# A change to a kernel

A Trainium2 kernel in Tile. Each change is traced through the code before it is run; then its result is given, and at the end why.

## The inputs

From the reference program:

~~~python
D_MODEL = 1024
BATCH = 1
SEQ = 512
DEPTH = 1
CHUNK = 64
CONV_WIDTH = 31
CONV_DIM = D_MODEL
RWKV_DIM = D_MODEL
RWKV_HEAD = 64
RWKV_HEADS = RWKV_DIM // RWKV_HEAD
DECAY_LORA = 64
AAA_LORA = 64
GATE_LORA = 128
D_FF = 4 * D_MODEL
N_BRANCH = 2
RMS_EPS = 1e-6
LN_EPS = 1e-5
GN_EPS = 64e-5
RWKV_COLS = 3 * RWKV_DIM + DECAY_LORA + AAA_LORA + GATE_LORA
IN_COLS = 2 * CONV_DIM + RWKV_COLS + N_BRANCH * D_MODEL
kernel_name = 'hybrid_conformer_rwkv7_adaln_block'
_first_inputs = setup_inputs
_narrow_inputs = setup_inputs
~~~

The reference program's inputs, by name, type and shape:

~~~text
x: float32 [1, 512, 1024]
c: float32 [1, 1024]
w_ada: float32 [1, 1024, 6144]
b_ada: float32 [1, 6144]
g_norm1: float32 [1, 1024]
w_in: float32 [1, 1024, 7424]
conv_w: float32 [1, 31, 1024]
conv_b: float32 [1, 1024]
conv_ln_g: float32 [1, 1024]
conv_ln_b: float32 [1, 1024]
w_conv_pw: float32 [1, 1024, 1024]
b_conv_pw: float32 [1, 1024]
rwkv_mix: float32 [1, 3328]
rwkv_w0: float32 [1, 1024]
rwkv_w2: float32 [1, 64, 1024]
rwkv_a0: float32 [1, 1024]
rwkv_a2: float32 [1, 64, 1024]
rwkv_g2: float32 [1, 128, 1024]
rwkv_k_k: float32 [1, 1024]
rwkv_k_a: float32 [1, 1024]
rwkv_r_k: float32 [1, 16, 64]
rwkv_gn_g: float32 [1, 1024]
rwkv_gn_b: float32 [1, 1024]
w_rwkv_o: float32 [1, 1024, 1024]
w_out: float32 [1, 1024, 1024]
g_norm2: float32 [1, 1024]
w_ff1: float32 [1, 1024, 4096]
w_ff2: float32 [1, 4096, 1024]
g_final: float32 [1024]
~~~

## The kernel

This version passes the check below. Parts that the changes do not touch are left out, as marked.

~~~python
from contextlib import ExitStack, contextmanager
import concourse.bass as bass
import concourse.tile as tile
from concourse import mybir
from concourse._compat import with_exitstack
F32 = mybir.dt.float32
F32R = mybir.dt.float32r
AF = mybir.ActivationFunctionType
ALU = mybir.AluOpType
AX = mybir.AxisListType
PSUM = bass.MemoryType.PSUM
P = 128
T = 512
D = 1024
KC = 8
C = 64
NCH = 8
TAPS = 31
WINDOWS = ("cccckk|rrgg", "vvcccckk|rrgg", "vvcccckk|rrgg", "vvggggg|ggggg")
STAGE, BELOW, STEPS = 4, 10, 2
OFF = 5
EARLY = 2
PAD = TAPS - 1
KAPPA = 0.6065306597126334
VEC = {}
_n = 0
for _name, _w in (
    ("c", 8), ("b_ada", 48), ("g_norm1", 8), ("conv_b", 8), ("ln_g", 8), ("ln_b", 8), ("b_pw", 8),
    ("mix", 26), ("w0", 8), ("a0", 8), ("k_k", 8), ("k_a", 8), ("r_k", 8), ("gn_g", 8), ("gn_b", 8),
    ("g_norm2", 8), ("g_final", 8), ("conv_w", 8 * TAPS),
):
    VEC[_name] = (_n, _w)
    _n += _w
NVEC = _n
CST = {}
# ... lines 36 to 39 left out
NCST = _n
@with_exitstack
def tile_block(ctx: ExitStack, tc: tile.TileContext, xT, vec, cst, x0, w_ada, w_in, w2a2, g2w,
               w_pw, w_o, w_out, w_ff1, w_ff2, out):
    nc = tc.nc
    sb = ctx.enter_context(tc.tile_pool(name="sb", bufs=1))
    pools = {}
    ps = ctx.enter_context(tc.tile_pool(name="ps", bufs=1, space=PSUM))
    dve, act, pool, pe = nc.vector, nc.scalar, nc.gpsimd, nc.tensor
    cnt = [0]
    def nm(s):
        cnt[0] += 1
        return f"{s}{cnt[0]}"
    @contextmanager
    def forward(section, g=0, shift=True):
        off = FORWARD[section][g]
        if not off:
            yield
            return
        with tc.high_priority(offset=off):
            a = tc.cur_priority
            yield
            n = tc.cur_priority - a
        if shift:
            tc.cur_priority += n
    A2 = {"BK", "Pt", "s4", "X", "tm", "TT", "kk", "w2t"}
    def t2k(shape=(P, T), dt=F32, tag="t2k", bufs=9):
        home = sb if tag == "t2k" else pools["A2" if tag in A2 else "A"]
        return home.tile(list(shape), dt, name=nm(tag), tag=tag, bufs=bufs)
    def b8(dt=F32, shape=(P, 4, T)):
        return sb.tile(list(shape), dt, name=nm("b8"), tag="b8", bufs=4)
    def g8(dt=F32, shape=(P, 4, T)):
        return pools["B"].tile(list(shape), dt, name=nm("g8"), tag="g8", bufs=8)
    def psum(tag, bufs, shape=(P, T), name=None):
        return ps.tile(list(shape), F32, name=nm(name or tag), tag=tag, bufs=bufs)
    def pmisc(shape=(P, T), name="misc"):
        return psum("misc", 2, shape, name)
    vt = sb.tile([P, NVEC], F32, name="vt")
    ct = sb.tile([P, NCST - P], F32, name="ct")
    def V(name, j=0, w=1):
        o = VEC[name][0] + j
        return vt[:, o:o + w]
    def K(name):
        o, w = CST[name]
        return ct[:, o:o + w]
    ident, gmask, blk32 = (K(n) for n in ("ident", "gmask", "blk32"))
    ones = sb.tile([P, P], F32, name="ones")
    pool.memset(ones, 1.0)
    cmask = sb.tile([P, T], F32, name="cmask")
# ... lines 89 to 91 left out
    cols = sb.tile([P, 136], F32, name="cols")
# ... lines 93 to 99 left out
    for i, e in enumerate((1e-6, 1e-5, 64e-5)):
        pool.memset(eps[:, i:i + 1], e)
    def weighted_sum(dst, terms, split=None):
        so_far, n = psum("acc", 1), len(terms)
        def add(i0, i1):
            for i in range(i0, i1):
                row, col = terms[i]
                if i == 0:
                    dve.tensor_scalar(so_far, row, col, None, ALU.mult)
                else:
                    dve.scalar_tensor_tensor(dst if i == n - 1 else so_far, row, col, so_far, ALU.mult, ALU.add)
        add(0, split or n)
        return lambda: add(split, n)
    def weighted_steps(dst, terms, base):
        so_far, n = psum("acc", 1), len(terms)
        for i, (row, col) in enumerate(terms):
            dve.scalar_tensor_tensor(dst if i == n - 1 else so_far, row, col, so_far if i else base, ALU.mult, ALU.add)
            yield 1
    def ada_sum(m, half, pieces, alloc):
        c0 = m * D + half * 512
        acc = sb.tile([P, 512], F32, name=nm("asum"), tag="asum", bufs=2)
        kc, rows = 0, []
        for n in pieces:
            wa = alloc(n)
            nc.sync.dma_start(wa, w_ada[kc * P:(kc + n) * P, c0:c0 + 512].rearrange("(k p) c -> p k c", p=P))
            rows += [(wa[:, i, :], csil[:, kc + i:kc + i + 1]) for i in range(n)]
            kc += n
        weighted_sum(acc, rows)
        return acc
    def ada_col(m, sums):
        pc = pmisc((P, 8))
        for half in range(2):
            for j in range(4):
                o = pc[:, half * 4 + j:half * 4 + j + 1]
                pe.matmul(o, sums[half][:, j * P:(j + 1) * P], ones[:, 0:1], start=True, stop=True)
        dve.tensor_tensor(ada[:, m * 8:m * 8 + 8], pc, V("b_ada", m * 8, 8), ALU.add)
    def rms_sum(src, ssum, kc):
        if kc == 0:
            act.activation(ssum, src, AF.Square)
        else:
            sq = sb.tile([P, T], F32, name=nm("nsq"), tag="nsq", bufs=2)
            act.activation(sq, src, AF.Square)
            dve.tensor_tensor(ssum, ssum, sq, ALU.add)
    def bcast_rows(dst, rows):
        for q in range(4):
            pe.matmul(dst[:, q * P:(q + 1) * P], e4[:, q, :], rows, start=True, stop=True)
    def rms_rows(pq, sq, start, stop):
        for q in range(4):
            pe.matmul(pq[32 * q:32 * q + 32, :], ones[:, 0:32], sq[:, q * P:(q + 1) * P], start=start, stop=stop,
                      tile_position=(0, 32 * q))
    def rms_finish(ssum, ei):
        pq = pmisc((P, P))
        rms_rows(pq, ssum, True, True)
        return rms_tail(pq, ei)
    def rms_tail(pq, ei):
        rt = sb.tile([P, P], F32, name=nm("nrm"), tag="nrm", bufs=1)
        act.activation(rt, pq, AF.Sqrt, scale=1.0 / D, bias=eps[:, ei:ei + 1])
        dve.reciprocal(rt, rt)
        pr = pmisc((P, T), "rmsb")
        bcast_rows(pr, rt)
        return pr
    def pair(al=None):
        t = [(al or b8)(F32R) for _ in range(2)]
        return lambda kc: t[kc // 4][:, kc % 4, :]
    last, last_low, dense_log = [None], [None], []
    def wload(src, r0, c0, own=None):
        raw = sb.tile([P, KC, P], F32, name=nm("raw"), tag="raw", bufs=2)
        nc.sync.dma_start(raw, src[r0:r0 + D, c0:c0 + P].rearrange("(k p) c -> p k c", p=P))
        wH, wL = ((own or sb).tile([P, KC, P], F32R, name=nm(n), tag="e" + n if own else n, bufs=2) for n in ("wH", "wL"))
        act.copy(wH, raw)
        last_low[0] = pool.tensor_tensor(wL, raw, wH, ALU.subtract)
        return wH, wL, raw
    def wmul(w, aH, aL):
        wH, wL, raw = w
        acc, steps = psum("mm", 3), []
        for kc in range(KC):
            steps.append(pe.matmul(acc, wH[:, kc, :], aH(kc), start=kc == 0, stop=False))
            steps.append(pe.matmul(acc, wH[:, kc, :], aL(kc), start=False, stop=False))
            steps.append(pe.matmul(acc, wL[:, kc, :], aH(kc), start=False, stop=kc == KC - 1))
        last[0] = steps[-1]
        dense_log.append(steps)
        return acc
    def dense(src, r0, c0, aH, aL):
        return wmul(wload(src, r0, c0), aH, aL)
    def after_dense():
        return tc.issue_after(last[0].ins)
    @contextmanager
    def amid(n, d=-1):
        with forward("amid", shift=False), tc.issue_after(dense_log[d][n].ins):
            yield
    def shift_mul(raw, col, eng):
        with tc.issue_after(last_low[0].ins):
            eng.tensor_tensor(raw, raw, col.unsqueeze(2).to_broadcast([P, KC, P]), ALU.mult)
        return raw
    def chunk_sum(raw):
        red = t2k((P, P))
        dve.reduce_sum(red, raw.rearrange("p k c -> p c k"), AX.X)
        return red
    def shift_col(dst, raw, col, eng):
        red = chunk_sum(shift_mul(raw, col, eng))
        with after_dense():
            pe.matmul(dst, red, ones[:, 0:1], start=True, stop=True)
    def w_in_block(c0):
        return dense(w_in, 0, c0, hH, hL)
    def shifted(acc, dst, j):
        act.activation(dst, acc, AF.Copy, scale=mix1[:, j:j + 1])
        dve.scalar_tensor_tensor(dst[:, 1:T], acc[:, 0:T - 1], V("mix", j), dst[:, 1:T], ALU.mult, ALU.add)
    stM = ExitStack()
    mid = stM.enter_context(tc.tile_pool(name="mid", bufs=1))
    st0 = ExitStack()
    start = st0.enter_context(tc.tile_pool(name="start", bufs=1))
    order = ExitStack()
    order.enter_context(tc.manual_schedule())
    xt = [start.tile([P, 4, T], F32, name=nm("xb"), tag="xb", bufs=2) for i in range(2)]
# ... lines 214 to 220 left out
    def wa_load(m, half, pieces, homes=()):
        c0, kc, r = m * D + half * 512, 0, []
        for n in pieces:
            wa = homes[kc // 4][:, kc % 4:kc % 4 + n] if homes else start.tile([P, n, 512], F32, name=nm("wa"), tag="wa", bufs=5)
            nc.sync.dma_start(wa, w_ada[kc * P:(kc + n) * P, c0:c0 + 512].rearrange("(k p) c -> p k c", p=P))
            r += [wa[:, i, :] for i in range(n)]
            kc += n
        return r
    def wa_sum(acc, rows, kcs):
        for kc in kcs:
            dve.scalar_tensor_tensor(acc, rows[kc], csil[:, kc:kc + 1], acc, ALU.mult, ALU.add)
    def wa_acc():
        return sb.tile([P, 512], F32, name=nm("asum"), tag="asum", bufs=2)
    def wa_cols(pc, w, col):
        for j in range(4):
            pe.matmul(pc[:, j:j + 1], w[:, j * P:(j + 1) * P], col, start=True, stop=True)
    def warm(n):
        t = psum("ch", 1)
        for i in range(n):
            pe.matmul(t[:, 0:P], ones, cmask[:, 0:P], start=True, stop=True)
    gal = lambda dt: start.tile([P, 4, T], dt, name=nm("g8"), tag="g8", bufs=4)
    gH, gL = pair(gal), pair(gal)
    early = [D, 0, D + P, P]
    ew = [tuple((sb if n < 2 and i < 2 else start).tile([P, KC, P], dt, name=nm("ew"), tag=tag if n < 2 and i < 2 else "e" + tag,
# ... lines 245 to 248 left out
    def early_load(half):
        for (wH, wL, raw), c0 in zip(ew, early):
            nc.sync.dma_start(raw[:, half * 4:half * 4 + 4], w_in[half * 512:half * 512 + 512, c0:c0 + P].rearrange("(k p) c -> p k c", p=P))
    def early_high(i, half):
        k = slice(half * 4, half * 4 + 4)
        act.copy(ew[i][0][:, k], ew[i][2][:, k])
    def early_low(i, half, eng):
        wH, wL, raw = ew[i]
        k = slice(half * 4, half * 4 + 4)
        eng.tensor_tensor(wL[:, k], raw[:, k], wH[:, k], ALU.subtract)
    def early_mul(i, kcs):
        (wH, wL, raw), acc = ew[i], eacc_p[i]
        for kc in kcs:
            pe.matmul(acc, wH[:, kc, :], gH(kc), start=kc == 0, stop=False)
            pe.matmul(acc, wL[:, kc, :], gH(kc), start=False, stop=False)
            last[0] = pe.matmul(acc, wH[:, kc, :], gL(kc), start=False, stop=kc == KC - 1)
    def early_rows(kc):
        for i in range(4):
            early_mul(i, (kc,))
    def scale(half, pcs):
        b, o = slice(8 + half * 4, 12 + half * 4), slice(half * 4, half * 4 + 4)
        for i, pc in enumerate(pcs):
            dve.tensor_tensor(ada[:, b], pc, ada[:, b] if i else V("b_ada", 8 + half * 4, 4), ALU.add)
        dve.scalar_tensor_tensor(G1[:, o], ada[:, b], 1.0, V("g_norm1", half * 4, 4), ALU.add, ALU.mult)
    def scaled_high(kc):
        act.activation(gH(kc), x0f(kc), AF.Copy, scale=G1[:, kc:kc + 1])
    def scaled_low(kc):
        dve.scalar_tensor_tensor(gL(kc), x0f(kc), G1[:, kc:kc + 1], gH(kc), ALU.mult, ALU.subtract)
    def normed(kc):
        pool.tensor_tensor(x0f(kc), x0f(kc), rs, ALU.mult)
    pq = pmisc((P, P))
    for kc in range(KC):
        sq = sb.tile([P, T], F32, name=nm("nsq"), tag="nsq", bufs=2)
# ... lines 282 to 343 left out
    blk = start.tile([P, P], F32, name="blk")
# ... lines 345 to 347 left out
    for i in range(4):
# ... lines 349 to 352 left out
        if i % 2:
            zp[i // 2] = mid.tile([P, PAD + T], F32, name=nm("z"), tag="z", bufs=3)
# ... lines 355 to 368 left out
    def h_row(kc):
        t = t2k()
        if kc % 2:
            act.activation(t, x0f(kc), AF.Identity, scale=G1[:, kc:kc + 1], bias=ada[:, kc:kc + 1])
        else:
            dve.tensor_scalar(t, x0f(kc), G1[:, kc:kc + 1], ada[:, kc:kc + 1], ALU.mult, ALU.add)
        rows.append(t)
    def low_rank_mul(i, kc):
        acc, (wH, wL, raw) = lacc[i], lw[i]
        pe.matmul(acc, wH[:, kc, :], hH(kc), start=kc == 0, stop=False)
        pe.matmul(acc, wL[:, kc, :], hH(kc), start=False, stop=False)
        last[0] = pe.matmul(acc, wH[:, kc, :], hL(kc), start=False, stop=kc == KC - 1)
# ... lines 381 to 395 left out
    blkr = mid.tile([P, P], F32R, name="blkr")
    act.copy(blkr, blk)
    xwa = t2k()
    sgx = mid.tile([P, T], F32, name="sgx")
    shifted(lacc[0], xwa, 24)
    act.activation(xwa[0:64, :], xwa[0:64, :], AF.Tanh)
    XW, XA = (mid.tile([P, T], F32R, name=n) for n in ("XW", "XA"))
# ... lines 403 to 413 left out
    csum = mid.tile([P, T], F32, name="csum")
    dram = ctx.enter_context(tc.tile_pool(name="dram", bufs=1, space=bass.MemoryType.DRAM))
    conv_d = [dram.tile([P, T], F32, name=f"conv{j}", tag=f"conv{j}") for j in range(KC)]
    queue, ready, zs = [], {}, [None] * KC
    anchor = [None]
    def pin(i):
        return tc.keep_in_program_order(i)
    def block(c0, done):
        wH, wL, raw = wload(w_in, 0, c0)
        acc = psum("mm", 3)
        for kc in range(KC):
            for n, (a_, b_) in enumerate(((wH, hH), (wH, hL), (wL, hH))):
                end = kc == KC - 1 and n == 2
                pin(pe.matmul(acc, a_[:, kc, :], b_(kc), start=kc == n == 0, stop=end))
                if end:
                    done(acc)
                yield
    def fill(n):
        while n and queue:
            name, gen = queue[0]
            if next(gen, gen) is gen:
                ready[name] = True
                queue.pop(0)
            else:
                n -= 1
    def need(name):
        while name not in ready:
            fill(1)
    def conv_in(p):
        sz = []
        def gate(acc):
            sz.append(t2k(tag="cv", bufs=2))
            act.activation(sz[0], acc, AF.Sigmoid)
        def times(acc):
            z = mid.tile([P, PAD + T], F32, name=nm("z"), tag="z", bufs=3)
            pool.memset(z[:, 0:PAD], 0.0)
            dve.tensor_tensor(z[:, PAD:], acc, sz[0], ALU.mult)
            set_z(p, z)
        return [((p, "b"), block(D + p * P, gate)), ((p, "z"), block(p * P, times))]
    def set_z(p, z):
        def taps():
            base = t2k(tag="co", bufs=2)
            w = lambda j: V("conv_w", p * TAPS + j)
            act.activation(base, z[:, 0:T], AF.Identity, scale=w(0), bias=V("conv_b", p))
            for j in range(1, OFF):
                t = sb.tile([P, T], F32, name=nm("nsq"), tag="nsq", bufs=2)
                act.activation(t, z[:, j:j + T], AF.Copy, scale=w(j))
                pool.tensor_tensor(base, base, t, ALU.add)
            yield 0
            o = csum if p == 0 else t2k(tag="co", bufs=2)
            yield from weighted_steps(o, [(z[:, j:j + T], w(j)) for j in range(OFF, TAPS)], base)
            nc.sync.dma_start(conv_d[p], o)
            if p:
                pool.tensor_tensor(csum, csum, o, ALU.add)
        taps_left.append(taps())
        next(taps_left[-1])
    taps_left = []
    def tap(n=1):
        for _ in range(n):
            while taps_left:
                if anchor[0] is None:
                    got = next(taps_left[0], 0)
                else:
                    with tc.issue_after(anchor[0]):
                        got = next(taps_left[0], 0)
                if got != 0:
                    break
                taps_left.pop(0)
    NB = 2
    yo_d = [dram.tile([P, T], F32, name=f"yo{j}", tag=f"yo{j}") for j in range(KC)]
    vb_d = [dram.tile([P, T], F32, name=f"vb{j}", tag=f"vb{j}") for j in range(KC)]
    def r3(ap):
        return ap.rearrange("p (c t) -> p c t", t=C)
    def atile(tag, shape, bufs=1):
        return pools["A2" if tag in A2 else "A"].tile(list(shape), F32, name=nm(tag), tag=tag, bufs=bufs)
    class Grp:
        pass
    def group(g):
        G = Grp()
        G.g, G.blocks = g, [g * NB + b for b in range(NB)]
        G.k, G.a, G.sg, G.sq, G.r, G.v, G.vb = ([None] * NB for _ in range(7))
        G.Pt, G.Pi, G.BK, G.kkn, G.kp, G.bonus = ([None] * NB for _ in range(6))
        return G
    def k_block(G, b):
        def done(acc):
            p = G.blocks[b]
            G.k[b] = t2k(tag="kk", bufs=2)
            shifted(acc, G.k[b], 8 + p)
            G.sq[b] = t2k()
            act.activation(G.sq[b], G.k[b], AF.Square, scale=V("k_k", p))
        return ("k", G.blocks[b]), block(R0 + D + G.blocks[b] * P, done)
    def r_block(G, b):
        def done(acc):
            G.r[b] = t2k()
            shifted(acc, G.r[b], G.blocks[b])
        return ("r", G.blocks[b]), block(R0 + G.blocks[b] * P, done)
    def v_block(G, b):
        def done(acc):
            G.v[b] = t2k()
            shifted(acc, G.v[b], 16 + G.blocks[b])
        return ("v", G.blocks[b]), block(R0 + 2 * D + G.blocks[b] * P, done)
    def low_rank(G, b):
        p = G.blocks[b]
        w2t = pools["A2"].tile([P, 2, P], F32, name=nm("w2t"), tag="w2t", bufs=1)
        nc.sync.dma_start(w2t, w2a2[:, :, p * P:(p + 1) * P])
        w2H = pools["A2"].tile([P, 2, P], F32R, name=nm("w2H"), tag="w2H", bufs=1)
        w2L = pools["A2"].tile([P, P], F32R, name=nm("w2L"), tag="w2L", bufs=1)
        act.copy(w2H, w2t)
        for i in range(2):
            o = slice(64 * i, 64 * i + 64)
            dve.tensor_tensor(w2L[o], w2t[o, i], w2H[o, i], ALU.subtract)
        pw, pa = pmisc(name="pw"), pmisc(name="pa")
        for i, (dst, X) in enumerate(((pw, XW), (pa, XA))):
            o = slice(64 * i, 64 * i + 64)
            pin(pe.matmul(dst, w2H[:, i], X, start=True, stop=False))
            pin(pe.matmul(dst, w2L[o], X[o], start=False, stop=True))
        G.sg[b], G.a[b] = t2k(), t2k()
        act.activation(G.sg[b], pw, AF.Sigmoid, bias=V("w0", p))
        act.activation(G.a[b], pa, AF.Sigmoid, bias=V("a0", p))
        dve.tensor_tensor_scan(G.sg[b], cmask, G.sg[b], 0.0, ALU.mult, ALU.add)
    def norms(G):
        pss = pmisc((P, NB, P), "ss")
        for b in range(NB):
            for q in range(4):
                pin(pe.matmul(pss[32 * q:32 * q + 32, b, :], blk32, G.sq[b][:, q * P:(q + 1) * P], start=True, stop=True,
                              tile_position=(0, 32 * q)))
        G.rn = t2k((P, NB, P), tag="rn", bufs=1)
        G.sqrt = act.activation(G.rn, pss, AF.Sqrt)
        dve.tensor_scalar(G.rn, G.rn, 1e-12, None, ALU.max)
        dve.reciprocal(G.rn, G.rn)
        G.PC = atile("PC", (P, NB, NCH), 2)
        for b in range(NB):
            Pt = G.Pt[b] = atile("Pt", (P, NCH, C + 1), 2)
            pool.memset(Pt[:, :, 0:1], 1.0)
            G.Pi[b] = t2k()
            with tc.issue_after(G.sqrt.ins):
                act.activation(Pt[:, :, 1:], r3(G.sg[b]), AF.Exp, scale=-KAPPA)
                act.activation(G.Pi[b], G.sg[b], AF.Exp, scale=KAPPA)
            pool.tensor_copy(G.PC[:, b, :], Pt[:, :, C])
    def decay_k(G, b):
        p, k, a = G.blocks[b], G.k[b], G.a[b]
        prn = pmisc(name="prn")
        for q in range(4):
            pin(pe.matmul(prn[:, q * P:(q + 1) * P], e4[:, q, :], G.rn[:, b, :], start=True, stop=True))
        kkn = G.kkn[b] = t2k()
        dve.scalar_tensor_tensor(kkn, k, V("k_k", p), prn, ALU.mult, ALU.mult)
        BK = G.BK[b] = atile("BK", (P, NCH, 3 * C), 2)
        ka = t2k()
        pool.tensor_tensor(ka, kkn, a, ALU.mult)
        dve.tensor_tensor(BK[:, :, C:2 * C], r3(ka), r3(G.Pi[b]), ALU.mult)
        act.activation(a, a, AF.Identity, scale=V("k_a", p), bias=ka1[:, p:p + 1])
        kp = G.kp[b] = t2k()
        pool.tensor_tensor(kp, k, a, ALU.mult)
        dve.tensor_tensor(BK[:, :, 0:C], r3(kp), r3(G.Pi[b]), ALU.mult)
        act.copy(BK[64:128, :, 2 * C:3 * C], BK[64:128, :, 0:C])
    def mul_ar(G, b):
        p, r = G.blocks[b], G.r[b]
        if b == 0:
            G.AR = atile("AR", (P, NB, NCH, 2 * C))
        dve.scalar_tensor_tensor(G.AR[:, b, :, 0:C], r3(G.kkn[b]), -1.0, G.Pt[b][:, :, 0:C], ALU.mult, ALU.mult)
        dve.tensor_tensor(G.AR[:, b, :, C:2 * C], r3(r), G.Pt[b][:, :, 1:], ALU.mult)
        dve.scalar_tensor_tensor(r, r, V("r_k", p), G.kp[b], ALU.mult, ALU.mult)
        rH, rL = t2k(dt=F32R), t2k(dt=F32R)
        act.copy(rH, r)
        pool.tensor_tensor(rL, r, rH, ALU.subtract)
        G.bonus[b] = rH, rL
    def transposed(G, b, cq):
        if b == cq == 0:
            G.bkT = atile("bkT", (P, NB, NCH, 2, C))
        pt = pmisc((P, 4, 2, C), "bkt")
        for i in range(4):
            pin(pe.transpose(pt[:, i].rearrange("p e t -> p (e t)"), G.BK[b][:, cq * 4 + i, 0:2 * C], ident))
        cs = slice(cq * 4, cq * 4 + 4)
        act.copy(G.bkT[:, b, cs, 0, :], pt[:, :, 0, :])
        act.copy(G.bkT[0:64, b, cs, 1, :], pt[64:128, :, 1, :])
        act.copy(G.bkT[64:128, b, cs, 1, :], pt[0:64, :, 1, :])
    def gram(G, b, e, cq):
        if b == e == cq == 0:
            G.G = atile("G", (P, NB, 2, NCH, P))
        pg = pmisc((P, 4, P), "pG")
        for i in range(4):
            c = cq * 4 + i
            pin(pe.matmul(pg[:, i, :], G.BK[b][64 * e:64 * e + 64, c, C * e:C * e + 2 * C],
                          G.AR[64 * e:64 * e + 64, b, c, :], start=True, stop=True))
        dve.tensor_tensor(G.G[:, b, e, cq * 4:cq * 4 + 4, :], pg,
                          gmask.unsqueeze(1).to_broadcast([P, 4, P]), ALU.mult)
    def values(G, b):
        if b == 0:
            G.UV = atile("UV", (P, NB, NCH, 2, C))
        v, p = G.v[b], G.blocks[b]
        pv = pmisc((P, 4, 2, C), "pv")
        for i in range(4):
            pin(pe.transpose(pv[:, i].rearrange("p e t -> p (e t)"), v[:, i * P:(i + 1) * P], ident))
        for par in range(2):
            for e in range(2):
                act.copy(G.UV[64 * e:64 * e + 64, b, par::2, e, :], pv[64 * par:64 * par + 64, :, e, :])
        rH, rL = G.bonus[b]
        pb = pmisc(name="bonus")
        pin(pe.matmul(pb, blkr, rH, start=True, stop=False))
        pin(pe.matmul(pb, blkr, rL, start=False, stop=True))
        dve.tensor_tensor(v, pb, v, ALU.mult)
        nc.sync.dma_start(vb_d[p], v)
    def products(G):
        for b in range(NB):
            need(("r", G.blocks[b]))
            mul_ar(G, b)
        for b in range(NB):
            for cq in range(2):
                transposed(G, b, cq)
                fill(3)
            for e in range(2):
                for cq in range(2):
                    gram(G, b, e, cq)
                fill(3)
    def group_solve(G):
        U = NB * NCH
        AD = atile("s4", (P, NB, NCH, 32), 2)
        for q in range(4):
            d, e = q % 2, 1 - q // 2
            act.copy(AD[32 * q:32 * q + 32], G.G[32 * q:32 * q + 32, :, e, :, 32 * d:32 * d + 32])
        tap(3)
        AT = atile("s4", (P, 32, 32), 2)
        anchor[0] = dve.transpose(AT, AD.rearrange("p b c t -> p t (b c)").unsqueeze(2).to_broadcast([P, 32, 2, U])).ins
        X = psum("Y", 1, (P, 32, 16))
        act.copy(X, xi)
        tmp = atile("tm", (P, 144))
        for s in range(31):
            n, w = 31 - s, s // 2 + 1
            tv = tmp[:, 0:n * w].rearrange("p (t c) -> p t c", c=w)
            dve.tensor_tensor(tv, AT[:, s + 1:32, s].unsqueeze(2).to_broadcast([P, n, w]),
                              X[:, s, 0:w].unsqueeze(1).to_broadcast([P, n, w]), ALU.mult)
            anchor[0] = dve.tensor_tensor(X[:, s + 1:32, 0:w], tv, X[:, s + 1:32, 0:w], ALU.add).ins
            if s % STEPS == STEPS - 1:
                tap()
        Xf = atile("s4", (P, 32, 16, 2), 2)
        act.copy(Xf[:, :, :, 0], X)
        dve.stream_shuffle(Xf[:, :, :, 1], Xf[:, :, :, 0], [(i + 16) % 32 for i in range(32)])
        Xv = Xf.rearrange("p t c h -> p t (c h)")
        T1 = atile("s4", (P, 32, 32), 2)
        dve.transpose(T1.rearrange("p u c -> p c u"), Xv.rearrange("p t c -> p c t"))
        TT = atile("TT", (P, 32, 32))
        anchor[0] = dve.transpose(TT.rearrange("p u t -> p t u"), Xv).ins
        for q in range(4):
            d, e = q % 2, 1 - q // 2
            act.copy(G.G[32 * q:32 * q + 32, :, e, :, 32 * d:32 * d + 32],
                     TT[32 * q:32 * q + 32, 0:U, :].rearrange("p (b c) t -> p b c t", b=NB))
        G.T1, G.TT = T1, TT
    def group_solve2(G):
        U = NB * NCH
        T1, TT = G.T1, G.TT
        W = atile("s4", (P, U, 32), 2)
        pw = pmisc((P, U, 32), "sW")
        px = pmisc((P, NB, NCH, 32), "sX")
        los = ((0, 1), (64, 0))
        for u in range(U):
            for lo, e in los:
                pin(pe.matmul(pw[lo + 32:lo + 64, u, :], G.G[lo:lo + 32, u // NCH, e, u % NCH, 32:64], T1[lo:lo + 32, u, :],
                          start=True, stop=True, tile_position=(lo, lo + 32)))
        for lo, e in los:
            act.copy(W[lo + 32:lo + 64], pw[lo + 32:lo + 64])
        fill(BELOW)
        for u in range(U):
            for lo, e in los:
                pin(pe.matmul(px[lo:lo + 32, u // NCH, u % NCH, :], W[lo + 32:lo + 64, u, :], TT[lo + 32:lo + 64, u, :],
                          start=True, stop=True, tile_position=(lo + 32, lo)))
        for lo, e in los:
            act.copy(G.G[lo:lo + 32, :, e, :, 32:64], px[lo:lo + 32])
    def group_chain(G, between):
        Y = atile("Yt", (P, NCH // 2, NB, 2, C))
        S = None
        heads = [(b, e) for b in range(NB) for e in range(2)]
        for c in range(NCH):
            pf = psum("ch", 1, (P, NB, C))
            for b, e in heads:
                lo, ot = 64 * e, 64 * (1 - e)
                if S is not None:
                    pin(pe.matmul(pf[ot:ot + 64, b, :], G.AR[lo:lo + 64, b, c, 0:C], S[lo:lo + 64, b, :],
                                  start=True, stop=False))
                pin(pe.matmul(pf[ot:ot + 64, b, :], G.G[lo:lo + 64, b, e, c, 0:C], G.UV[lo:lo + 64, b, c, e, :],
                              start=S is None, stop=True))
            Fs = atile("F", (P, NB, C), 2)
            act.copy(Fs, pf)
            if c in between:
                between[c]()
            fill(STAGE if c else BELOW)
            pu = psum("ch", 1, (P, NB, C))
            for b, e in heads:
                ot = 64 * (1 - e)
                pin(pe.matmul(pu[ot:ot + 64, b, :], G.G[ot:ot + 64, b, e, c, 0:C], Fs[ot:ot + 64, b, :],
                              start=True, stop=True))
            act.copy(G.UV[64:128, :, c, 0, :], pu[64:128])
            dve.tensor_copy(G.UV[0:64, :, c, 1, :], pu[0:64])
            fill(STAGE)
            if c < NCH - 1:
                pn = psum("ch", 1, (P, NB, C))
                for b, e in heads:
                    lo = 64 * e
                    pin(pe.matmul(pn[lo:lo + 64, b, :], G.bkT[:, b, c, e, :], G.UV[:, b, c, e, :], start=True, stop=True))
                Sn = atile("S", (P, NB, C), 2)
                pcb = G.PC[:, :, c].unsqueeze(2).to_broadcast([P, NB, C])
                if S is None:
                    dve.tensor_tensor(Sn, pn, pcb, ALU.mult)
                else:
                    sp = atile("sp", (P, NB, C))
                    dve.tensor_tensor(sp, pn, S, ALU.add)
                    dve.tensor_tensor(Sn, sp, pcb, ALU.mult)
            if c % 2 == 0:
                py = psum("Y", 1, (P, NB, 2, C))
            for b in range(NB):
                o = py[64 * (c % 2):64 * (c % 2) + 64, b]
                if c:
                    pin(pe.matmul(o, G.AR[:, b, c, C:2 * C], Sd[c % 3][:, b], start=True, stop=False))
                for e in range(2):
                    pin(pe.matmul(o[:, e, :], G.G[:, b, e, c, C:2 * C], G.UV[:, b, c, e, :], start=not c, stop=not c or e == 1))
            if c % 2:
                act.copy(Y[:, c // 2], py)
            if c < NCH - 1:
                S = Sn
                for e in range(2):
                    act.copy(Sd[(c + 1) % 3][64 * e:64 * e + 64, :, e, :], S[64 * e:64 * e + 64])
            tap(2)
        return Y
    def group_post(g, G, Y):
        N = NCH * NB
        Yv = Y.rearrange("p c b e i -> p (c b e) i")
        st = atile("st", (P, 4, N))
        dve.reduce_sum(st[:, 0, :], Yv, AX.X)
        dve.tensor_scalar(st[:, 0, :], st[:, 0, :], 1.0 / C, None, ALU.mult)
        dve.tensor_tensor(Yv, Yv, st[:, 0, :].unsqueeze(2).to_broadcast([P, N, C]), ALU.subtract)
        for i in range(0, N, N // 2):
            sq = t2k((P, N // 2, C))
            act.activation(sq, Yv[:, i:i + N // 2], AF.Square)
            dve.reduce_sum(st[:, 1, i:i + N // 2], sq, AX.X)
        act.activation(st[:, 2, :], st[:, 1, :], AF.Sqrt, scale=1.0 / C, bias=eps[:, 2:3])
        dve.reciprocal(st[:, 3, :], st[:, 2, :])
        dve.tensor_tensor(Yv, Yv, st[:, 3, :].unsqueeze(2).to_broadcast([P, N, C]), ALU.mult)
        yield
        for b in range(NB):
            p = g * NB + b
            o = t2k(tag="vb", bufs=2)
            nc.sync.dma_start(o, vb_d[p])
            G.vb[b] = o
            pt = pmisc(name="post")
            for c in range(NCH // 2):
                pin(pe.transpose(pt[:, c * P:(c + 1) * P], Y[:, c, b].rearrange("p e i -> p (e i)"), ident))
            dve.scalar_tensor_tensor(o, pt, V("gn_g", p), o, ALU.mult, ALU.add)
            fill(6)
            g2t = pools["A"].tile([P, P], F32, name=nm("g2t"), tag="g2t", bufs=1)
            nc.sync.dma_start(g2t, g2w[:, p * P:(p + 1) * P])
            pg = pmisc(name="g2")
            pin(pe.matmul(pg, g2t, sgx, start=True, stop=True))
            dve.scalar_tensor_tensor(o, o, V("gn_b", p), pg, ALU.add, ALU.mult)
            if g < 3:
                nc.sync.dma_start(yo_d[p], o)
    stA, stA2 = ExitStack(), ExitStack()
    pools["A"] = stA.enter_context(tc.tile_pool(name="rwkv", bufs=1))
    pools["A2"] = stA2.enter_context(tc.tile_pool(name="rwkv2", bufs=1))
    xi = pools["A2"].tile([P, 32, 16], F32, name="xi")
    nc.sync.dma_start(xi, x0.rearrange("p (t c) -> p t c", c=16))
    GT0 = R0 + 3 * D + 2 * P
    gate_d = [dram.tile([P, T], F32, name=f"gate{j}", tag=f"gate{j}") for j in range(16)]
    def gate_in(j):
        def done(acc):
            t = t2k(tag="cv", bufs=2)
            act.activation(t, acc, AF.Sigmoid)
            nc.sync.dma_start(gate_d[j], t)
        return ("g", j), block(GT0 + j * P, done)
    def gate_out(j):
        t = t2k()
        nc.sync.dma_start(t, gate_d[j])
        return t
    conv_blocks = iter([x for p in range(2, KC) for x in conv_in(p)])
    gates = iter(range(16))
    pending = {}
    def enqueue(items, G, Gn):
        count = {}
        for kind in items:
            b = count[kind] = count.get(kind, -1) + 1
            queue.append({"c": lambda: next(conv_blocks), "g": lambda: gate_in(next(gates)), "k": lambda: k_block(Gn, b),
                          "r": lambda: r_block(Gn, b), "v": lambda: v_block(G, b)}[kind]())
    Sd = [pools["A"].tile([P, NB, 2, C], F32, name=f"Sd{i}") for i in range(3)]
    for t in Sd:
        pool.memset(t, 0.0)
    G = group(0)
    queue += [f(G, b) for f in (k_block, r_block, v_block) for b in range(NB)]
    fill(62)
    pcol = pmisc((P, 4), "pcol")
    for i in range(4):
        pin(pe.matmul(pcol[:, i:i + 1], reds[i], ones[:, 0:1], start=True, stop=True))
        fill(3)
    ecol = cols[:, 112:116]
    act.copy(ecol, pcol)
    for p in range(2):
        act.activation(eacc[2 * p], eacc[2 * p], AF.Sigmoid, bias=ecol[:, 2 * p:2 * p + 1])
        za = eacc[2 * p + 1]
        dve.scalar_tensor_tensor(za, za, ecol[:, 2 * p + 1:2 * p + 2], eacc[2 * p], ALU.add, ALU.mult)
        set_z(p, zp[p])
    low_rank(G, 0)
    fill(6)
    low_rank(G, 1)
    tap(8)
    fill(10)
    norms(G)
    tap(8)
    fill(20)
    decay_k(G, 0)
    fill(6)
    decay_k(G, 1)
    tap(8)
    fill(24)
    products(G)
    need(("v", 1))
    post = None
    for g in range(4):
        solve, chain = WINDOWS[g].split("|")
        Gn = group(g + 1) if g < 3 else None
        enqueue(solve, G, Gn)
        group_solve(G)
        tap(4)
        if g:
            need(("v", G.blocks[1]))
        fill(12)
        for b in range(NB):
            values(G, b)
            tap(4)
            fill(12)
        if post:
            next(post, 0)
            tap(4)
        if g < 3:
            need(("k", Gn.blocks[0]))
            low_rank(Gn, 0)
            tap(4)
            need(("k", Gn.blocks[1]))
        else:
            need(("g", 10))
        enqueue(chain, G, Gn)
        fill(4)
        group_solve2(G)
        if g == 3:
            stA2.close()
        between = {}
        if g < 3:
            between = {0: lambda: low_rank(Gn, 1), 1: lambda: norms(Gn), 4: lambda: decay_k(Gn, 0), 5: lambda: decay_k(Gn, 1)}
        Y = group_chain(G, between)
        post = group_post(g, G, Y)
        if g < 3:
            products(Gn)
            next(post)
            G = Gn
    next(post)
    fill(30)
    next(post, 0)
    while queue:
        fill(1)
    tap(200)
    stC = ExitStack()
    cpool = stC.enter_context(tc.tile_pool(name="convh", bufs=1))
    yal = lambda dt: cpool.tile([P, 4, T], dt, name=nm("c8"), tag="c8", bufs=4)
    yH, yL = pair(yal), pair(yal)
    for j in range(KC):
        if j < 6:
            t = t2k()
            nc.sync.dma_start(t, yo_d[j])
        else:
            t = G.vb[j - 6]
        act.copy(yH(j), t)
        dve.tensor_tensor(yL(j), t, yH(j), ALU.subtract)
    adac = lambda n: cpool.tile([P, n, 512], F32, name=nm("adac"), tag="adac", bufs=2)
    cH, cL = pair(), pair()
    ct8 = []
    for j in range(KC):
        gt = t2k(tag="cv", bufs=2)
        nc.sync.dma_start(gt, gate_d[8 + j])
        acc = dense(w_o, 0, j * P, yH, yL)
        dve.tensor_tensor(gt, acc, gt, ALU.mult)
        nc.sync.dma_start(gate_d[8 + j], gt)
        if j == 1:
            with after_dense():
                pm = pmisc(name="mean")
                pe.matmul(pm, ones, csum, start=True, stop=True)
            mean = csum
            act.activation(mean, pm, AF.Copy, scale=1.0 / D)
            for i in range(KC):
                ct8.append(t2k())
                nc.sync.dma_start(ct8[i], conv_d[i])
        if j == 2:
            pq = pmisc((P, P))
        if j in (2, 3, 4, 5):
            for i in (2 * j - 4, 2 * j - 3):
                t = ct8[i]
                pool.tensor_tensor(t, t, mean, ALU.subtract)
                sq = sb.tile([P, T], F32, name=nm("nsq"), tag="nsq", bufs=2)
                act.activation(sq, t, AF.Square)
                with after_dense():
                    rms_rows(pq, sq, i == 0, i == KC - 1)
        if j == 6:
            plr = sb.tile([P, T], F32, name=nm("nsq"), tag="nsq", bufs=2)
            with after_dense():
                act.copy(plr, rms_tail(pq, 1))
            for i in range(KC):
                t = ct8[i]
                dve.tensor_tensor(t, t, plr, ALU.mult)
                act.activation(t, t, AF.Silu, scale=V("ln_g", i), bias=V("ln_b", i))
                act.copy(cH(i), t)
                dve.tensor_tensor(cL(i), t, cH(i), ALU.subtract)
        if j in (0, 2):
            if j == 0:
                sums = []
            sums.append(ada_sum(2, j // 2, (1,) * 8, adac))
        if j == 4:
            with after_dense():
                ada_col(2, sums)
            sums = [ada_sum(4, 0, (1,) * 8, adac)]
    stC.close()
    stA.close()
    stM.close()
    pools["B"] = ctx.enter_context(tc.tile_pool(name="late", bufs=1))
    adan = lambda n: pools["B"].tile([P, n, 512], F32, name=nm("adaw"), tag="adaw", bufs=2)
    mH, mL = pair(g8), pair(g8)
    x1t = [pools["B"].tile([P, 4, T], F32, name=nm("x1"), tag="x1", bufs=2) for i in range(2)]
    x1 = lambda j: x1t[j // 4][:, j % 4, :]
    for j in range(KC):
        gt, m1 = gate_out(j), gate_out(8 + j)
        acc = dense(w_pw, 0, j * P, cH, cL)
        dve.scalar_tensor_tensor(gt, acc, V("b_pw", j), gt, ALU.add, ALU.mult)
        dve.tensor_tensor(gt, gt, m1, ALU.add)
        act.copy(mH(j), gt)
        dve.tensor_tensor(mL(j), gt, mH(j), ALU.subtract)
        if j == 1:
            sums.append(ada_sum(4, 1, (4, 4), adan))
        if j == 3:
            with after_dense():
                ada_col(4, sums)
            dve.scalar_tensor_tensor(G2, ada[:, 32:40], 1.0, V("g_norm2", 0, 8), ALU.add, ALU.mult)
        if j == 4:
            sums = [ada_sum(3, 0, (4, 4), adan)]
        if j in (3, 6):
            i = j // 6
            nc.sync.dma_start(x1t[i], xT[i * 512:(i + 1) * 512].rearrange("(k p) t -> p k t", p=P))
    ssum = t2k()
    gH, gL = pair(g8), pair(g8)
    for j in range(KC):
        acc = dense(w_out, 0, j * P, mH, mL)
        dve.scalar_tensor_tensor(x1(j), acc, ada[:, 16 + j:17 + j], x1(j), ALU.mult, ALU.add)
        act.activation(gH(j), x1(j), AF.Copy, scale=G2[:, j:j + 1])
        dve.scalar_tensor_tensor(gL(j), x1(j), G2[:, j:j + 1], gH(j), ALU.mult, ALU.subtract)
        rms_sum(x1(j), ssum, j)
        if j == 1:
            sums.append(ada_sum(3, 1, (4, 4), adan))
        if j == 3:
            with after_dense():
                ada_col(3, sums)
            reds = []
            for f in range(EARLY):
                raw = pools["B"].tile([P, KC, P], F32, name=nm("kraw"), tag="kraw", bufs=EARLY)
                nc.sync.dma_start(raw, w_ff1[:, f * P:(f + 1) * P].rearrange("(k p) c -> p k c", p=P))
                reds.append(shift_mul(raw, ada[:, 24:32], pool))
    rH, rL = pair(g8), pair(g8)
    def relu2(f, src, bias=None):
        t = t2k()
        if bias is None:
            act.activation(t, src, AF.Relu)
        else:
            act.activation(t, src, AF.Relu, bias=bias)
        dve.tensor_tensor(t, t, t, ALU.mult)
        act.copy(rH(f), t)
        dve.tensor_tensor(rL(f), t, rH(f), ALU.subtract)
# ... lines 982 to 1028 left out
    for half in range(2):
# ... lines 1030 to 1036 left out
        sq = sb.tile([P, 256], F32, name=nm("nsq"), tag="nsq", bufs=2)
        act.activation(sq, xo, AF.Square)
        pq = pmisc((P, 64))
        for src, at in ((ssum, half * 256), (sq, 0)):
# ... lines 1041 to 1043 left out
        rt = sb.tile([P, 64], F32, name=nm("nrm"), tag="nrm", bufs=1)
        act.activation(rt, pq, AF.Sqrt, scale=1.0 / D, bias=eps[:, 0:1])
# ... lines 1046 to 1057 left out
_INS = ["xT", "vec", "cst", "x0", "w_ada", "w_in", "w2a2", "g2w", "w_pw", "w_o", "w_out", "w_ff1", "w_ff2"]
# ... lines 1059 to 1061 left out
    def put(name, a):
        o, w = CST[name]
        c[:, o:o + w] = a
# ... lines 1065 to 1074 left out
def _layout(inputs):
    import numpy as np
    def col(a):
        return np.asarray(a).reshape(-1, P).T
    I = {k: np.asarray(v) for k, v in inputs.items()}
# ... lines 1080 to 1094 left out
def kernel(**inputs):
# ... lines 1096 to 1101 left out
    for name in _INS:
        a = np.ascontiguousarray(laid[name])
        arrays[f"in_{name}_dram"] = a
        args.append(nc.dram_tensor(f"in_{name}_dram", a.shape, mybir.dt.from_np(a.dtype), kind="ExternalInput").ap())
    args.append(nc.dram_tensor("out_0_dram", (D, T), F32, kind="ExternalOutput").ap())
# ... lines 1107 to 1111 left out
~~~

## The check

Each version is built for the chip and then run in the instruction-level simulator with its race detector on. The run must end, and the outputs must be finite and agree with the reference within bounds. A version can fail by a data race, a semaphore race, a deadlock, NaN or inf, wrong values, a read of memory that it has not written, or a refusal by the build. The simulator fills memory that was never written with NaN and refuses most reads of bytes that still belong to an earlier tile. Tile gives a tile its slot at its first write; tiles of one tag take their slots in the order in which the code first writes them, while other ready work may be reordered; a deadlock over slots is found when the kernel is built. The race detector takes semaphore waits and drains, with what follows from them, as order. Queue order serves between TensorE's matmuls and transposes, except in the row-tile case below; on another engine it does not order a compute instruction's write after an earlier compute instruction's read, whatever the distance. It also counts as data races, when nothing orders them, two engines on one PSUM bank and 32-partition quadrant, reads included; two matmuls from different row tiles of one tiling mode into one bank and quadrant; and two Pool instructions in which different Q7 cores both read or both write the same 16 partitions, the cores being counted from each operand's start partition. A wait on an engine's compute instruction covers its earlier compute instructions. Most reads of SBUF or PSUM bytes last written under another tensor's name are refused, padding included.

## Change 1, to the kernel above

~~~diff
--- before.py
+++ after.py
@@ -16,8 +16,9 @@
 C = 64
 NCH = 8
 TAPS = 31
-WINDOWS = ("cccckk|rrgg", "vvcccckk|rrgg", "vvcccckk|rrgg", "vvggggg|ggggg")
+WINDOWS = ("cccckk|rrg", "vvcccckk|rrgg", "vvcccckk|rrgg", "vvgggggg|ggggg")
 STAGE, BELOW, STEPS = 4, 10, 2
+URGENT = 600
 OFF = 5
 EARLY = 2
 PAD = TAPS - 1
@@ -452,7 +453,7 @@
         return [((p, "b"), block(D + p * P, gate)), ((p, "z"), block(p * P, times))]
     def set_z(p, z):
         def taps():
-            base = t2k(tag="co", bufs=2)
+            base = csum if p == 0 else t2k(tag="co", bufs=2)
             w = lambda j: V("conv_w", p * TAPS + j)
             act.activation(base, z[:, 0:T], AF.Identity, scale=w(0), bias=V("conv_b", p))
             for j in range(1, OFF):
@@ -460,11 +461,10 @@
                 act.activation(t, z[:, j:j + T], AF.Copy, scale=w(j))
                 pool.tensor_tensor(base, base, t, ALU.add)
             yield 0
-            o = csum if p == 0 else t2k(tag="co", bufs=2)
-            yield from weighted_steps(o, [(z[:, j:j + T], w(j)) for j in range(OFF, TAPS)], base)
-            nc.sync.dma_start(conv_d[p], o)
+            yield from weighted_steps(base, [(z[:, j:j + T], w(j)) for j in range(OFF, TAPS)], base)
+            nc.sync.dma_start(conv_d[p], base)
             if p:
-                pool.tensor_tensor(csum, csum, o, ALU.add)
+                pool.tensor_tensor(csum, csum, base, ALU.add)
         taps_left.append(taps())
         next(taps_left[-1])
     taps_left = []
@@ -539,6 +539,7 @@
                               tile_position=(0, 32 * q)))
         G.rn = t2k((P, NB, P), tag="rn", bufs=1)
         G.sqrt = act.activation(G.rn, pss, AF.Sqrt)
+    def decays(G):
         dve.tensor_scalar(G.rn, G.rn, 1e-12, None, ALU.max)
         dve.reciprocal(G.rn, G.rn)
         G.PC = atile("PC", (P, NB, NCH), 2)
@@ -559,11 +560,12 @@
         dve.scalar_tensor_tensor(kkn, k, V("k_k", p), prn, ALU.mult, ALU.mult)
         BK = G.BK[b] = atile("BK", (P, NCH, 3 * C), 2)
         ka = t2k()
-        pool.tensor_tensor(ka, kkn, a, ALU.mult)
+        eng = pool if G.g else dve
+        eng.tensor_tensor(ka, kkn, a, ALU.mult)
         dve.tensor_tensor(BK[:, :, C:2 * C], r3(ka), r3(G.Pi[b]), ALU.mult)
         act.activation(a, a, AF.Identity, scale=V("k_a", p), bias=ka1[:, p:p + 1])
         kp = G.kp[b] = t2k()
-        pool.tensor_tensor(kp, k, a, ALU.mult)
+        eng.tensor_tensor(kp, k, a, ALU.mult)
         dve.tensor_tensor(BK[:, :, 0:C], r3(kp), r3(G.Pi[b]), ALU.mult)
         act.copy(BK[64:128, :, 2 * C:3 * C], BK[64:128, :, 0:C])
     def mul_ar(G, b):
@@ -572,7 +574,9 @@
             G.AR = atile("AR", (P, NB, NCH, 2 * C))
         dve.scalar_tensor_tensor(G.AR[:, b, :, 0:C], r3(G.kkn[b]), -1.0, G.Pt[b][:, :, 0:C], ALU.mult, ALU.mult)
         dve.tensor_tensor(G.AR[:, b, :, C:2 * C], r3(r), G.Pt[b][:, :, 1:], ALU.mult)
-        dve.scalar_tensor_tensor(r, r, V("r_k", p), G.kp[b], ALU.mult, ALU.mult)
+    def bonus_parts(G, b):
+        r = G.r[b]
+        dve.scalar_tensor_tensor(r, r, V("r_k", G.blocks[b]), G.kp[b], ALU.mult, ALU.mult)
         rH, rL = t2k(dt=F32R), t2k(dt=F32R)
         act.copy(rH, r)
         pool.tensor_tensor(rL, r, rH, ALU.subtract)
@@ -692,7 +696,8 @@
                 pin(pe.matmul(pf[ot:ot + 64, b, :], G.G[lo:lo + 64, b, e, c, 0:C], G.UV[lo:lo + 64, b, c, e, :],
                               start=S is None, stop=True))
             Fs = atile("F", (P, NB, C), 2)
-            act.copy(Fs, pf)
+            with tc.high_priority(offset=URGENT):
+                act.copy(Fs, pf)
             if c in between:
                 between[c]()
             fill(STAGE if c else BELOW)
@@ -701,22 +706,26 @@
                 ot = 64 * (1 - e)
                 pin(pe.matmul(pu[ot:ot + 64, b, :], G.G[ot:ot + 64, b, e, c, 0:C], Fs[ot:ot + 64, b, :],
                               start=True, stop=True))
-            act.copy(G.UV[64:128, :, c, 0, :], pu[64:128])
-            dve.tensor_copy(G.UV[0:64, :, c, 1, :], pu[0:64])
+            with tc.high_priority(offset=URGENT):
+                act.copy(G.UV[64:128, :, c, 0, :], pu[64:128])
+                dve.tensor_copy(G.UV[0:64, :, c, 1, :], pu[0:64])
             fill(STAGE)
+            if c < NCH - 1 and S is not None:
+                sp = atile("sp", (P, NB, C))
+                for b in range(NB):
+                    act.activation(sp[:, b], S[:, b], AF.Copy, scale=G.PC[:, b, c:c + 1])
             if c < NCH - 1:
                 pn = psum("ch", 1, (P, NB, C))
                 for b, e in heads:
                     lo = 64 * e
                     pin(pe.matmul(pn[lo:lo + 64, b, :], G.bkT[:, b, c, e, :], G.UV[:, b, c, e, :], start=True, stop=True))
                 Sn = atile("S", (P, NB, C), 2)
-                pcb = G.PC[:, :, c].unsqueeze(2).to_broadcast([P, NB, C])
-                if S is None:
-                    dve.tensor_tensor(Sn, pn, pcb, ALU.mult)
-                else:
-                    sp = atile("sp", (P, NB, C))
-                    dve.tensor_tensor(sp, pn, S, ALU.add)
-                    dve.tensor_tensor(Sn, sp, pcb, ALU.mult)
+                with tc.high_priority(offset=URGENT):
+                    if S is None:
+                        anchor[0] = dve.tensor_tensor(Sn, pn, G.PC[:, :, c].unsqueeze(2).to_broadcast([P, NB, C]), ALU.mult).ins
+                    else:
+                        for b in range(NB):
+                            anchor[0] = dve.scalar_tensor_tensor(Sn[:, b], pn[:, b], G.PC[:, b, c:c + 1], sp[:, b], ALU.mult, ALU.add).ins
             if c % 2 == 0:
                 py = psum("Y", 1, (P, NB, 2, C))
             for b in range(NB):
@@ -731,7 +740,7 @@
                 S = Sn
                 for e in range(2):
                     act.copy(Sd[(c + 1) % 3][64 * e:64 * e + 64, :, e, :], S[64 * e:64 * e + 64])
-            tap(2)
+            tap(2 if G.g < 3 else 4)
         return Y
     def group_post(g, G, Y):
         N = NCH * NB
@@ -747,6 +756,10 @@
         act.activation(st[:, 2, :], st[:, 1, :], AF.Sqrt, scale=1.0 / C, bias=eps[:, 2:3])
         dve.reciprocal(st[:, 3, :], st[:, 2, :])
         dve.tensor_tensor(Yv, Yv, st[:, 3, :].unsqueeze(2).to_broadcast([P, N, C]), ALU.mult)
+        g2 = []
+        for b in range(NB):
+            g2.append(t2k((P, P)))
+            nc.sync.dma_start(g2[b], g2w[:, (g * NB + b) * P:(g * NB + b + 1) * P])
         yield
         for b in range(NB):
             p = g * NB + b
@@ -758,10 +771,8 @@
                 pin(pe.transpose(pt[:, c * P:(c + 1) * P], Y[:, c, b].rearrange("p e i -> p (e i)"), ident))
             dve.scalar_tensor_tensor(o, pt, V("gn_g", p), o, ALU.mult, ALU.add)
             fill(6)
-            g2t = pools["A"].tile([P, P], F32, name=nm("g2t"), tag="g2t", bufs=1)
-            nc.sync.dma_start(g2t, g2w[:, p * P:(p + 1) * P])
             pg = pmisc(name="g2")
-            pin(pe.matmul(pg, g2t, sgx, start=True, stop=True))
+            pin(pe.matmul(pg, g2[b], sgx, start=True, stop=True))
             dve.scalar_tensor_tensor(o, o, V("gn_b", p), pg, ALU.add, ALU.mult)
             if g < 3:
                 nc.sync.dma_start(yo_d[p], o)
@@ -811,40 +822,37 @@
     low_rank(G, 0)
     fill(6)
     low_rank(G, 1)
-    tap(8)
     fill(10)
     norms(G)
-    tap(8)
-    fill(20)
+    fill(12)
+    decays(G)
+    fill(12)
     decay_k(G, 0)
     fill(6)
     decay_k(G, 1)
-    tap(8)
-    fill(24)
+    fill(26)
     products(G)
-    need(("v", 1))
+    post = None
     post = None
     for g in range(4):
         solve, chain = WINDOWS[g].split("|")
         Gn = group(g + 1) if g < 3 else None
         enqueue(solve, G, Gn)
         group_solve(G)
-        tap(4)
-        if g:
-            need(("v", G.blocks[1]))
+        for b in range(NB):
+            bonus_parts(G, b)
+        need(("v", G.blocks[1]))
         fill(12)
         for b in range(NB):
             values(G, b)
-            tap(4)
             fill(12)
         if post:
             next(post, 0)
-            tap(4)
         if g < 3:
             need(("k", Gn.blocks[0]))
             low_rank(Gn, 0)
-            tap(4)
             need(("k", Gn.blocks[1]))
+            low_rank(Gn, 1)
         else:
             need(("g", 10))
         enqueue(chain, G, Gn)
@@ -854,7 +862,7 @@
             stA2.close()
         between = {}
         if g < 3:
-            between = {0: lambda: low_rank(Gn, 1), 1: lambda: norms(Gn), 4: lambda: decay_k(Gn, 0), 5: lambda: decay_k(Gn, 1)}
+            between = {0: lambda: norms(Gn), 1: lambda: decays(Gn), 3: lambda: decay_k(Gn, 0), 5: lambda: decay_k(Gn, 1)}
         Y = group_chain(G, between)
         post = group_post(g, G, Y)
         if g < 3:
@@ -889,25 +897,24 @@
         dve.tensor_tensor(gt, acc, gt, ALU.mult)
         nc.sync.dma_start(gate_d[8 + j], gt)
         if j == 1:
+            act.activation(csum, csum, AF.Copy, scale=1.0 / D)
             with after_dense():
-                pm = pmisc(name="mean")
-                pe.matmul(pm, ones, csum, start=True, stop=True)
-            mean = csum
-            act.activation(mean, pm, AF.Copy, scale=1.0 / D)
+                mean = psum("Y", 1, name="mean")
+                pe.matmul(mean, ones, csum, start=True, stop=True)
             for i in range(KC):
                 ct8.append(t2k())
                 nc.sync.dma_start(ct8[i], conv_d[i])
         if j == 2:
             pq = pmisc((P, P))
-        if j in (2, 3, 4, 5):
-            for i in (2 * j - 4, 2 * j - 3):
+        if j in (2, 3, 4):
+            for i in range(3 * j - 6, min(3 * j - 3, KC)):
                 t = ct8[i]
-                pool.tensor_tensor(t, t, mean, ALU.subtract)
+                dve.tensor_tensor(t, t, mean, ALU.subtract)
                 sq = sb.tile([P, T], F32, name=nm("nsq"), tag="nsq", bufs=2)
                 act.activation(sq, t, AF.Square)
                 with after_dense():
                     rms_rows(pq, sq, i == 0, i == KC - 1)
-        if j == 6:
+        if j == 5:
             plr = sb.tile([P, T], F32, name=nm("nsq"), tag="nsq", bufs=2)
             with after_dense():
                 act.copy(plr, rms_tail(pq, 1))
@@ -921,7 +928,7 @@
             if j == 0:
                 sums = []
             sums.append(ada_sum(2, j // 2, (1,) * 8, adac))
-        if j == 4:
+        if j == 6:
             with after_dense():
                 ada_col(2, sums)
             sums = [ada_sum(4, 0, (1,) * 8, adac)]
@@ -942,7 +949,7 @@
         dve.tensor_tensor(mL(j), gt, mH(j), ALU.subtract)
         if j == 1:
             sums.append(ada_sum(4, 1, (4, 4), adan))
-        if j == 3:
+        if j == 4:
             with after_dense():
                 ada_col(4, sums)
             dve.scalar_tensor_tensor(G2, ada[:, 32:40], 1.0, V("g_norm2", 0, 8), ALU.add, ALU.mult)
~~~

### Trace

1. Hunks in order:
   - `WINDOWS`: gates per window change; `URGENT` is new.
   - `taps`: `base` is also the destination; tag `co`, tile `csum`.
   - `norms` is split into `norms` and `decays`.
   - `decay_k`: `eng` is DVE for group 0.
   - `mul_ar` is split, giving `bonus_parts`.
   - Chain: priority blocks; `sp` is now S scaled by PC on ScalarE; `Sn` is formed per b; `anchor[0]` is set from `Sn`.
   - `tap(2 if G.g < 3 else 4)`.
   - `g2` tiles move to `t2k((P, P))`.
   - Driver: `tap(8)` three times and `tap(4)` five times are removed; `low_rank(Gn, 1)` and the `between` entries move.
   - Mean: kept in PSUM tag `Y`, scaling before the matmul; the subtraction moves to DVE.
   - `ada_col` and row-sum steps move to other j.

2. Gates. Does `need(("g", 10))` still get its name? Chains 0 to 2 enqueue 1+2+2 = 5 gates (g0..g4), solve 3 adds six (g5..g10), and chain 3 adds five (g11..g15). The total is 16, so the name exists.

3. `csum` in place. For p = 0 the last term writes `base` while reading z and `so_far`, and the first term reads `base`. The p = 1 addition to `csum` is traced after generator 0 ends, because `tap` works only on `taps_left[0]`. The values stay the same up to rounding.

4. Chain algebra. Before: `(pn + S) * pcb`. After: `pn*PC + sp` with `sp = S*PC`. These agree. `G.PC[:, b, c:c + 1]` is [P, 1] in SBUF. Each DVE instruction has one PSUM tensor (`pn`) and one SBUF tensor (`sp`), which is legal. `decays` writes PC before the next group uses it.

5. Mean. `csum` is scaled by 1/D, then ones times `csum` gives the broadcast mean in PSUM. The DVE subtraction reads `t` from SBUF and `mean` from PSUM. GpSimd would not be allowed there (the Trainium skill's PSUM page says it cannot touch PSUM), and the diff moves the op to DVE. It closes.

6. Tap supply. `range(OFF, TAPS)` is 5..30, so 26 yields per conv. `group_solve` gives `tap(3)` plus one tap at s = 1, 3, ..., 29, which is 15 more: 18. The chain gives 8*2 = 16 for g < 3. All driver taps before the tail are gone. Cumulative numbers: solve 0 is 1..18, chain 0 is 19..34, solve 1 is 35..52, chain 1 is 53..68, solve 2 is 69..86, chain 2 is 87..102, solve 3 starts at 103. Conv p owns taps 26p+1 to 26p+26: p0 1..26, p1 27..52, p2 53..78, p3 79..104, p4 105..130.

7. Tag `z` has `bufs=3`: zp[0], zp[1], z2, and then z3 needs z0 back, z4 needs z1, z5 needs z2, z6 needs z3, z7 needs z4. Each z is read by its conv's last tap. `need(("k", Gn.blocks[0]))` forces all four `c` blocks of a window to be traced before the chain.

8. Window 0, first trip. z3's write waits for tap 26, traced at chain 0, c = 3. It keeps one `mm` bank (of 3) and one `cv` slot (of 2, holding `sz[0]`). The free slots serve k, r and g0. Question: does this stop PE? No. Two `mm` tiles and one `cv` slot still circulate, and tap 26 follows `Sn` of c = 3.

9. Window 1. z4 needs tap 52, already traced in solve 1. z5 needs tap 78, in solve 2. Again one `mm` and one `cv` are held, and g1, g2 pass through the other `cv` slot with their DMA. This trip closes too.

10. Window 2. z6 needs z3, whose last reader is tap 104. z7 needs z4, whose last reader is tap 130. The three slots then belong to z3, z4 and z5. So `times` of (6,z) and (7,z) cannot run: each leaves its `acc` in `mm` and its `sz[0]` in `cv`. Held: two of three `mm`, both `cv`.

11. What frees z3? Tap 103 and tap 104 are in `tap(3)` at the head of solve 3. They run under `tc.issue_after(anchor[0])`. `anchor[0]` was last set by `Sn` of chain 2 at c = 6, since c = 7 makes no `Sn`. Thus z6 waits for `Sn(6)`, which waits for the pinned matmuls into `pn` at c = 6.

12. What stands before `pn(6)` on PE? The queue is empty after `need(("k", Gn.blocks[1]))`, and then `rrgg` is enqueued. Matmuls issued by fill: `fill(4)` → 4; `fill(BELOW)` in `group_solve2` → 14; c = 0: 10+4 → 28; c = 1 → 36; c = 2 → 44; c = 3 → 52; c = 4 → 60; c = 5 → 68; c = 6: first fill → 72, second fill → 76. A block is 8*3 = 24 matmuls: r is 1..24, r is 25..48, g3 is 49..72, g4 starts at 73. An exhausted generator does not decrement n, so the numbers hold.

13. g3 takes the third `mm` bank. Its `done` needs `t2k(tag="cv", bufs=2)`, but both slots hold the gates of conv 6 and 7, read only by the blocked `times`. So g3's bank is not released. Matmul 73, the first of g4, is traced in the second `fill(STAGE)` of c = 6, before `pn = psum("ch", 1, ...)`, and needs a fourth `mm` tile.

14. The cycle: g4's matmul waits for an `mm` bank; the banks wait for z6, z7 and a `cv` slot; z6 waits for z3; z3 waits for tap 104; tap 104 waits for `Sn(6)`; `Sn(6)` waits for `pn(6)`, which `pin` keeps behind g4's matmul. Could priority break it? `high_priority` covers only the copies and `Sn`, not the pinned matmuls, and slots of one tag go out in code order.

15. Cross-check with the old taps: 24 before the loop and at least 38 per solve region plus 16 per chain give 24 + 2*54 + 38 = 170 by the start of chain 2, past 130. All z releases that a later z write waits for were traced before that chain, so the same `bufs` sufficed there.

16. Remaining places. `co` has base1, base2, base3 on 2 slots; base3 waits for conv 1's flush at tap 53, which blocks no PSUM bank. The `g2` tiles add two short `t2k` slots, written before use. The moved `ada_col(2, sums)` at j = 6 still precedes the next `sums`. `pq` at j = 2..5 is held across one `rms_tail`, with `misc` of 2. `G2` is computed at j = 4 of the w_pw loop, before the w_out loop reads it. None of these gives an earlier fault.

17. Weighing: the cycle of step 14 follows from fixed tap and fill counts, not from timing, and the slot deadlock is found at build, before any value is computed. The forecast is a deadlock in window 2, from removed taps that leave z3 in use behind the pinned g4 block.

Verdict before the run: it deadlocks (chance of passing: 5 in 100).

### Result

The version deadlocked.

~~~text
DeadlockException: Deadlock detected!
Tile z599_3574 (needed by I-3575, InstMemset from kernel.py::450) is waiting for a slot of tag 'z' of pool 'mid' (bufs=3); all of that tag's slots are held by z223_1347, z400_2399, z416_2484.
Tile co417_2487 (needed by I-2488, InstActivation from kernel.py::458) is waiting for a slot of tag 'co' of pool 'rwkv' (bufs=2); all of that tag's slots are held by co224_1350, co401_2402.
Tile nsq420_2495 (needed by I-2496, InstActivation from kernel.py::461) is waiting for a slot of tag 'nsq' of pool 'sb' (bufs=2); all of that tag's slots are held by nsq418_2489, nsq419_2492.
Tile AR735_4332 (needed by I-4334, InstTensorTensor from kernel.py::576) is waiting for a slot of tag 'AR' of pool 'rwkv' (bufs=1); all of that tag's slots are held by AR537_3160.
Tile cv722_4254 (needed by I-4255, InstActivation from kernel.py::789) is waiting for a slot of tag 'cv' of pool 'rwkv' (bufs=2); all of that tag's slots are held by cv587_3507, cv610_3626.
Tile mm727_4270 (needed by I-4271, InstMatmult from kernel.py::428) is waiting for a slot of tag 'mm' of pool 'ps' (bufs=3); all of that tag's slots are held by mm591_3515, mm614_3634, mm698_4100.
Tile wH774_4601 (needed by I-4603, InstTensorCopy from kernel.py::170) is waiting for a slot of tag 'wH' of pool 'sb' (bufs=2); all of that tag's slots are held by wH725_4266, wH769_4567.
Tile raw786_4682 (needed by I-4683, InstDMACopy from kernel.py::168) is waiting for a slot of tag 'raw' of pool 'sb' (bufs=2); all of that tag's slots are held by raw773_4599, raw778_4633.
If the tiles on a line above must be live at the same time, raise bufs= for their tag or give some of them another tag.
  line 1114, in kernel: with tile.TileContext(nc) as tc:
~~~

## Trying a fix

Steps 10 to 14 of the trace found this cycle: z599_3574 waits while z223_1347, z400_2399 and z416_2484 hold tag z; cv722_4254 and mm727_4270 then wait in turn. The tap supply set by `tap(2 if G.g < 3 else 4)`, once the driver taps were gone, must bring tap 104 before chain 2.

~~~diff
--- before.py
+++ after.py
@@ -741,5 +741,5 @@
                 for e in range(2):
                     act.copy(Sd[(c + 1) % 3][64 * e:64 * e + 64, :, e, :], S[64 * e:64 * e + 64])
-            tap(2 if G.g < 3 else 4)
+            tap(4)
         return Y
     def group_post(g, G, Y):
~~~

Each chain now supplies 32 taps: 50 after chain 0, 100 after chain 1, 118 after solve 2. Tap 104 frees z3 before chain 2; tap 130 frees z4 at c = 2 there, before any of its gates. Until then one mm bank and one cv slot are held, leaving two and one. Tag co also moves on: base5 needs the flush at tap 105. The risk is a t2k or late-section fault that the deadlock hid; hand counts of t2k stay within nine. Chance of passing: 83 in 100.

The patched version passed the check.

The pass confirms that four taps per chain step break the cycle; the deadlock is cured at the check, though the patched version was not run on a chip. The claim that the supply "must bring tap 104 before chain 2" is too strong: an early step of that chain would do, if its anchor precedes g4's first matmul. The patch keeps the driver taps out and gives up the lighter tap load of chains 0 to 2. The pass bears out the `t2k` count only in that no fault showed.

## Why change 1 failed

The rule comes from the check's text and the code: slots of one tag go out in code order, a slot is free only after its tile's last access (here a read), and `pin` keeps the matmul order. Before the change, the driver's `tap(8)` and `tap(4)` calls had every read of the older `z` tiles traced before chain 2, so no writer that chain 2 depended on waited for a tap inside it.

On a chip. The build stops while the instructions are being ordered, so no program exists and nothing reaches a chip.

The trace in hindsight. The forecast was right, and by the real cause. Steps 10 to 14 decided it; their tap and matmul counts recount correctly. Step 15 is false in "at least 38 per solve region": in window 0 `post` is None and `if g < 3` gives one `tap(4)`, so the region has 18 + 4 + 8 + 4 = 34 tap calls, and the sum is 24 + 50 + 54 + 38 = 166 calls, not 170; two of window 0's calls find `taps_left` used up, so 164 taps are traced, still past 130. Step 1's "`tap(4)` five times" holds for calls in windows 1 and 2, not for lines: four lines are deleted, one of them in the two-pass `for b in range(NB)` loop. Step 16 stopped at base3; by the same count base5 waits too, for conv 3's flush at tap 105. Its word "short" for the `g2` tiles' slots is wrong: they are loaded before the `yield` of `group_post` and, for g < 3, read only after the next window's `group_solve` and `values`. The failing result settles step 14's doubt whether priority breaks the cycle. No second fault appeared: the patched version passed with one line changed.

To carry over. When calls that advance a deferred generator are removed, recount at which call each rotating tile gets its last read, and check that no instruction which that call's anchor must wait for, pinned matmuls included, needs a PSUM bank or slot held, directly or through other waiting tiles, by the blocked writer.
